# A change to a kernel

A Trainium2 kernel in raw Bass. Each change is traced through the code before it is run; then its result is given, and at the end why.

## The inputs

From the reference program:

~~~python
D_MODEL = 1024
BATCH = 1
SEQ = 512
DEPTH = 2
NSA_HEADS = 8
NSA_KV_HEADS = 2
NSA_GROUP = NSA_HEADS // NSA_KV_HEADS
HEAD_DIM = 64
ROPE_DIMS = HEAD_DIM // 4
ROPE_THETA = 500000.0
CMP_BLOCK = 32
CMP_STRIDE = 16
CMP_HIDDEN = 2 * HEAD_DIM
SLC_BLOCK = 64
SLC_TOPK = 16
WINDOW = 512
Q_BLOCK = 128
SLC_Q_CHUNK = 32
NSA_WIDTH = NSA_HEADS * HEAD_DIM
KV_WIDTH = NSA_KV_HEADS * HEAD_DIM
S5_WIDTH = 256
S5_GROUP_CH = 16
S5_GROUPS = S5_WIDTH // S5_GROUP_CH
S5_STATE = 64
N_BRANCHES = 2
N_EXPERT_GROUPS = 4
EXPERTS_PER_GROUP = 8
N_EXPERTS = N_EXPERT_GROUPS * EXPERTS_PER_GROUP
EXPERT_TOP_K = 2
EXPERT_FF = 512
MOE_BLOCK = 128
RMS_EPS = 1e-6
NEG_BIG = -1e30
IN_COLS = NSA_WIDTH + 6 * KV_WIDTH + 3 * NSA_HEADS + S5_WIDTH + N_BRANCHES * D_MODEL
kernel_name = 'hybrid_nsa_s5_hiermoe_trunk'
~~~

The reference program's inputs, by name, type and shape:

~~~text
x: float32 [1, 512, 1024]
positions: int32 [1, 512]
norm_mix: float32 [2, 1024]
norm_ffn: float32 [2, 1024]
w_in: float32 [2, 1024, 3608]
q_gain: float32 [2, 64]
k_gain: float32 [2, 64]
cmp_k_pos: float32 [2, 32, 64]
cmp_k_w1: float32 [2, 2048, 128]
cmp_k_w2: float32 [2, 128, 64]
cmp_v_pos: float32 [2, 32, 64]
cmp_v_w1: float32 [2, 2048, 128]
cmp_v_w2: float32 [2, 128, 64]
s5_a_re: float32 [2, 16, 64]
s5_a_im: float32 [2, 16, 64]
s5_log_dt: float32 [2, 16]
s5_b_re: float32 [2, 16, 64, 16]
s5_b_im: float32 [2, 16, 64, 16]
s5_c_re: float32 [2, 16, 16, 64]
s5_c_im: float32 [2, 16, 16, 64]
s5_d: float32 [2, 256]
s5_glu: float32 [2, 256, 512]
proj_nsa: float32 [2, 512, 1024]
proj_s5: float32 [2, 256, 1024]
w_out: float32 [2, 1024, 1024]
router_group: float32 [2, 1024, 4]
router_group_bias: float32 [2, 4]
router_expert: float32 [2, 1024, 32]
router_expert_bias: float32 [2, 32]
expert_gate: float32 [2, 32, 1024, 512]
expert_up: float32 [2, 32, 1024, 512]
expert_down: float32 [2, 32, 512, 1024]
~~~

## The kernel

This version passes the check below. Parts that the changes do not touch are left out, as marked.

~~~python
from contextlib import ExitStack
import numpy as np
import concourse.bass as bass
from concourse import mybir
F32 = mybir.dt.float32
I32 = mybir.dt.int32
ALU = mybir.AluOpType
ACT = mybir.ActivationFunctionType
AX = mybir.AxisListType
P = 128
D = 1024
S = 512
NT = S // P
KD = D // P
DEPTH = 2
HEADS = 8
KVH = 2
GRP = HEADS // KVH
DH = 64
HALF = 8
NCMP = 31
CSTR = 16
# ... lines 23 to 28 stand in the diff
CAP = 64
PAIRS = NE // 2
NR = 4 + NE
# ... lines 32 to 36 left out
TWO_PI = 2 * np.pi
# ... lines 38 to 42 left out
CHUNKS = ([("w_in", C_U, KD, CW), ("w_in", C_KC, KD, CW), ("w_in", C_Q, KD, CW), ("w_in", C_Q + CW, KD, CW),
           ("w_in", C_KS, KD, CW), ("w_in", C_KS + CW, KD, CW)]
          + [("w_in", C_GA + CW * j, KD, CW) for j in range(8)]
# ... lines 46 to 61 stand in the diff
UNITS = [(qt, j, br) for qt in range(NT) for j in range(KVH) for br in range(3)]
def key_tiles(unit):
    qt, j, br = unit
# ... lines 65 to 67 left out
def trunk(nc, a, out):
    with ExitStack() as ctx:
        def sb(name, shape, dt=F32):
            return ctx.enter_context(nc.sbuf_tensor(name, shape, dt))
        sems = []
        def sem(name, layer=True):
            s = ctx.enter_context(nc.semaphore(name))
            if layer:
                sems.append(s)
            return s
        x = sb("x", [P, NT, D])
        h = sb("h", [P, NT, D])
        hT = sb("hT", [P, KD, S])
# ... lines 81 to 85 left out
        def view(at_kb, *shape):
            n = int(np.prod(shape))
            v = arena[:, int(at_kb * KB):int(at_kb * KB) + n]
            names = "abcd"[:len(shape)]
            if len(shape) == 1:
                return v
            return v.rearrange(f"p ({' '.join(names)}) -> p {' '.join(names)}", **dict(zip(names, shape)))
        gate_w = [gate_a[:, :, :], view(0, KD, FF)]
        up_w = [view(16, KD, FF), view(32, KD, FF)]
        down_w = [view(48, KF, D), view(64, KF, D)]
        xrow = view(80, D)
        xg = view(88, KD, 2 * CAP)
        hid = view(97, FF)
        actT = view(84, KF, P)
        silu = view(86, FF)
        yslot = view(92, D)
        ytok = [view(4 * i, D) for i in range(2 * NT)]
        ring = [view(8 * i, KD * CW) for i in range(NRING)]
        gates = view(24, 16, S)
        qn = view(56, 2, 12 * DH)
        qT = view(62, GRP, S)
        kT = view(70, 2, S)
        k2 = view(74, 4, S)
        w1 = view(82, 2, 16, P)
        prob = view(74, 2, GRP, S)
        pT = view(90, 4, S)
# ... lines 112 to 124 stand in the diff
        sq = spare[:, 0:D]
# ... lines 126 to 133 stand in the diff
        w2 = view(109, 2, DH)
        rt = view(100, 8, NT, NE)
        member = view(104, NT, NE)
        lg = view(106, NT, NR)
        ident = sb("ident", [P, P])
        causal = sb("causal", [P, P])
        before = sb("before", [P, P])
# ... lines 141 to 158 left out
        k_gain = sb("k_gain", [P, DH])
        cpos = sb("cpos", [P, 2, CSTR])
        w_r = sb("w_r", [P, KD, NR])
# ... lines 162 to 170 stand in the diff
        hb = sb("hb", [P, 2])
        kcT = sb("kcT", [P, NCMP + 1])
        nmax = sb("nmax", [P, 2, GRP])
# ... lines 174 to 181 left out
        table = view(96, P + 1).bitcast(I32)
        slot_tok = view(96.75, 1).bitcast(I32)
        MAXR = S // CAP
        h_rows = nc.dram_tensor("h_rows", (S, D), F32, kind="Internal").ap()
        y_rows = nc.dram_tensor("y_rows", (PAIRS * P, D), F32, kind="Internal").ap()
        tab_rows = nc.dram_tensor("tab_rows", (P * MAXR * PAIRS, 1), I32, kind="Internal").ap()
        cnt = sb("cnt", [P, 10])
        rounds = sb("rounds", [P, 1], I32)
        bank = ctx.enter_context(nc.psum_tensor("bank", [P, 8, 512], F32))
# ... lines 191 to 200 left out
        s5_in = sem("s5_in")
# ... lines 202 to 206 left out
                norm[w, n] = sem(f"{w}_{n}")
        pj_done = sem("pj_done")
        pj_evac = sem("pj_evac")
# ... lines 210 to 223 stand in the diff
        qk_root = sem("qk_root")
        qk_ready = sem("qk_ready")
        kcn_ready = sem("kcn_ready")
# ... lines 227 to 268 left out
        w_round = sem("w_round")
        comb_step = sem("comb_step")
        y_tok = [sem(f"y_tok{i}") for i in range(2 * NT)]
# ... lines 272 to 278 stand in the diff
            if c < 14:
                return pj_done, GIDX[("gate", 2 * (c - 6) + 1)] + 1
            if c < 17:
# ... lines 282 to 290 left out
            def sync(self, n=None):
                self.eng.wait_ge(self.s, self.n if n is None else n)
            def do(self, ins):
                self(ins)
                self.sync()
        def wait_reg(eng, s, value):
            eng.wait_ge(s, value)
            eng.sem_inc(tick, 1)
# ... lines 299 to 301 left out
        def lay(name, l):
            ap = a[name]
            if len(ap.shape) == 2:
                return ap[bass.ds(l, 1), :].rearrange("o n -> (o n)")
            if len(ap.shape) == 3:
                return ap[bass.ds(l, 1), :, :].rearrange("o m n -> (o m) n")
            return ap[bass.ds(l, 1), :, :, :].rearrange("o g m n -> (o g) m n")
        block = ctx.enter_context(nc.Block())
        @block.gpsimd
        def _(pool):
# ... lines 312 to 335 left out
            with pool.Fori(0, DEPTH) as l:
# ... lines 337 to 376 left out
                pool.sem_inc(cleared, 1)
        @block.sync
        def _(sp):
            sp.dma_start(x[:, :, :], a["x"][0].rearrange("(t p) d -> p t d", p=P)).then_inc(x_in, 16)
            sp.wait_ge(dve_const, N_DVE_CONST)
# ... lines 382 to 386 left out
            with sp.Fori(0, DEPTH) as l:
                def small(s, dst, src):
                    sp.dma_start(dst, src, allow_slow_non_contiguous=True).then_inc(s, 16)
                def weights(c):
# ... lines 391 to 393 left out
                    dst = ring[c % NRING].rearrange("p (k n) -> p k n", k=k)
                    if name == "proj_nsa":
                        src = lay(name, l)[:, col:col + n].rearrange("(j g d) n -> j d g n", j=KVH, g=GRP)
                        for j in range(KVH):
                            for g in range(GRP):
                                sp.dma_start(dst[DH * j:DH * j + DH, g, :], src[j, :, g, :]).then_inc(ring_in[c % NRING], 16)
                    else:
                        src = lay(name, l)[:, col:col + n].rearrange("(k p) n -> p k n", p=P)
                        sp.dma_start(dst, src).then_inc(ring_in[c % NRING], 16)
                small(gain_in, g_mix[:, :], lay("norm_mix", l).rearrange("(k p) -> p k", p=P))
                small(gain_in, g_ffn[:, :], lay("norm_ffn", l).rearrange("(p k) -> p k", p=P))
                weights(0)
                for i, name in enumerate(("s5_a_re", "s5_a_im")):
                    small(s5_in, sa[:, i, :], lay(name, l).rearrange("(t g) n -> (g n) t", g=2))
                dts = lay("s5_log_dt", l).rearrange("(t g) -> g t", g=2)
                for g in range(2):
                    small(s5_in, sa[DH * g:DH * g + DH, 2, :], dts[g:g + 1, :].broadcast_to([DH, NST]))
                for i, name in enumerate(("s5_b_re", "s5_b_im")):
                    small(s5_in, sbm[:, i, :, :], lay(name, l).rearrange("(t g) n c -> (g n) t c", g=2))
                for i, name in enumerate(("s5_c_re", "s5_c_im")):
                    cv = lay(name, l).rearrange("(k j g) c n -> k j g c n", k=2, g=2)
                    for k in range(2):
                        for j in range(4):
# ... lines 417 to 423 stand in the diff
                        small(mix_in, w1[:, i, m:m + 8, :],
                              lay(f"cmp_{c}_w1", l).rearrange("(m p) n -> p m n", p=P)[:, m:m + 8, :])
                    small(mix_in, cpos[:, i, :], lay(f"cmp_{c}_pos", l).rearrange("(m e) d -> (e d) m", e=2))
                    small(mix_in, w2[:, i, :], lay(f"cmp_{c}_w2", l))
                small(mix_in, w_ng[:, :, :], lay("w_in", l)[:, C_G:C_G + 24].rearrange("(k p) n -> p k n", p=P))
                small(mix_in, q_gain[:, :], lay("q_gain", l).partition_broadcast(P))
                small(mix_in, k_gain[:, :], lay("k_gain", l).partition_broadcast(P))
                small(mix_in, w_r[:, :, 0:4], lay("router_group", l).rearrange("(p k) n -> p k n", p=P))
                small(mix_in, w_r[:, :, 4:NR], lay("router_expert", l).rearrange("(p k) n -> p k n", p=P))
                small(mix_in, b_r[:, 0:4], lay("router_group_bias", l).partition_broadcast(P))
                small(mix_in, b_r[:, 4:NR], lay("router_expert_bias", l).partition_broadcast(P))
                small(mix_in, w_glu, lay("s5_glu", l).rearrange("(k p) n -> p k n", p=P))
# ... lines 436 to 439 left out
                def load_pair(p, it):
                    for n in ("gate", "up", "down"):
                        for e in range(2):
                            row = (l * NE + p * 2 + e)
                            dst, free, landed = {"gate": (gate_w[e], gate_free, gate_in[e]),
                                                 "up": (up_w[e], up_free, up_in[e]),
                                                 "down": (down_w[e], down_free, down_in[e])}[n]
                            src = a["expert_" + n][bass.ds(row, 1), :, :].rearrange("o (p k) n -> p (o k) n", p=P)
                            if it is not None:
                                wait_reg(sp, free, it)
                            sp.dma_start(dst, src).then_inc(landed, 16)
# ... lines 451 to 465 left out
        def _(pe):
# ... lines 467 to 484 left out
            def group(g):
                i = GIDX[g]
                if i >= NBANK:
                    pe.wait_ge(pj_evac, i - NBANK + 1)
                b = bank[:, i % NBANK, :]
                kind = g[0]
# ... lines 491 to 508 left out
                elif kind == "hid":
                    pe.wait_ge(mix_in, N_MIX_IN)
                    pe.wait_ge(pj_evac, GIDX[("vc" if g[1] else "kc", 0)] + 1)
                    for hh in range(KVH):
                        src = k2[:, 2 * g[1] + hh, :]
# ... lines 514 to 517 left out
                elif kind == "cmp":
                    pe.wait_ge(pj_evac, GIDX[("hid", g[1])] + 1)
# ... lines 520 to 522 left out
                elif kind == "tq":
                    t = g[1]
                    pe.wait_ge(qk_ready, t + 1)
                    for k in range(GRP):
                        r = pe.transpose(b[:, P * k:P * k + P], qn[:, t % 2, P * k:P * k + P], ident[:, :])
                elif kind == "tk":
                    t = g[1]
                    for k in range(2):
                        r = pe.transpose(b[:, P * k:P * k + P], qn[:, t % 2, 512 + P * k:512 + P * k + P], ident[:, :])
                elif kind == "tkc":
                    pe.wait_ge(kcn_ready, 1)
                    r = pe.transpose(b[:, 0:NCMP], kcn[0:NCMP, :], ident[0:NCMP, 0:NCMP])
                elif kind == "z":
                    pe.wait_ge(gelu_done, 2)
                    m = g[1]
# ... lines 538 to 575 stand in the diff
                keys = kcT[:, 0:NCMP] if br == CMPB else kT[:, br - 1, 0:nk]
                for g in range(GRP):
                    if n:
                        pe.wait_ge(exp_done, GRP * (n - 1) + g + 1)
                    rows = slice(DH * j, DH * j + DH)
                    pe.matmul(bank[:, g, 0:nk], qT[rows, g, P * qt:P * qt + P], keys[rows, :], start=True, stop=False)
                    if br == CMPB:
                        r = pe.matmul(bank[:, g, 0:nk], ident[:, :], cmpmask[:, qt, 0:NCMP], start=False, stop=True)
                    else:
                        r = pe.matmul(bank[:, g, P * qt:nk], ident[:, :], causal[:, :], start=False, stop=True)
# ... lines 586 to 651 left out
            def experts():
# ... lines 653 to 668 left out
                with pe.Fori(0, nb) as b:
                    with pe.Fori(0, PAIRS) as p:
# ... lines 671 to 681 left out
                        for f in range(KF):
                            r = pe.transpose(bank[:, 6, P * f:P * f + P], hid[:, f:FF:KF], ident[:, :])
# ... lines 684 to 692 left out
            pe.wait_ge(pool_const, N_POOL)
            pe.wait_ge(dve_const, N_DVE_CONST)
            with pe.Fori(0, DEPTH) as l:
# ... lines 696 to 702 stand in the diff
                pe.wait_ge(pj_evac, len(GROUPS))
                scores(0)
                for n in range(len(UNITS)):
# ... lines 706 to 717 left out
        def _(act):
# ... lines 719 to 728 left out
            def evac(g):
                i = GIDX[g]
                act.wait_ge(pj_done, i + 1)
# ... lines 732 to 738 stand in the diff
                        rows = slice(DH * hh, DH * hh + DH)
                        act.activation(k2[0:DH, o + hh, :], b[rows, :], ACT.Copy)
                        r = act.activation(k2[DH:P, o + hh, 0:S - 1], b[rows, 1:S], ACT.Copy)
                elif kind == "tok":
                    r = act.activation(raw[:, g[2], CW * (g[1] - 2):CW * (g[1] - 1)], b[:, 0:CW], ACT.Copy)
                elif kind == "ng":
                    r = act.activation(gsig.rearrange("p t n -> p (t n)"), b[:, 0:24 * NT], ACT.Sigmoid)
                elif kind == "gate":
                    r = act.activation(gates[:, g[1], :], b, ACT.Sigmoid)
                elif kind == "hid":
                    act.activation(hb[:, g[1]:g[1] + 1], b[:, 2 * NCMP:2 * NCMP + 1], ACT.Copy).then_inc(act_chain, 1)
                    act.wait_ge(act_chain, g[1] + 1)
                    r = act.activation(gcmp[:, g[1], 0:2 * NCMP], b[:, 0:2 * NCMP], ACT.Gelu_apprx_tanh,
                                       bias=hb[:, g[1]:g[1] + 1])
                elif kind == "cmp":
                    r = act.activation((kcraw if g[1] == 0 else vcs)[0:NCMP, :], b[0:NCMP, 0:P], ACT.Copy)
                elif kind == "tq":
                    r = act.activation(qT[:, :, P * g[1]:P * g[1] + P], b.rearrange("p (g t) -> p g t", g=GRP), ACT.Copy)
                elif kind == "tk":
                    r = act.activation(kT[:, :, P * g[1]:P * g[1] + P],
                                       b[:, 0:2 * P].rearrange("p (g t) -> p g t", g=2), ACT.Copy)
# ... lines 760 to 766 left out
                r.then_inc(pj_evac, 1)
# ... lines 768 to 779 left out
            def evac_probs(n):
                qt, j, br = UNITS[n]
                w = NCMP if br == CMPB else P
                for kt in range(key_tiles(UNITS[n])):
# ... lines 784 to 789 left out
                    act.activation(pT[0:w, c % 4, :], bank[0:w, 4, :], ACT.Copy).then_inc(evac_act, 1)
                if br == WIN:
                    act.wait_ge(pv_done, first_tr(n + 1))
                    rows = slice(DH * j, DH * j + DH)
                    act.activation(oT[rows, :, P * qt:P * qt + P],
                                   bank[rows, 6 + (n // 3) % 2, :].rearrange("p (g t) -> p g t", g=GRP), ACT.Copy)\
# ... lines 796 to 800 left out
            with act.Fori(0, DEPTH) as l:
                sums("mix")
                act.wait_ge(s5_in, N_S5_IN)
                act.activation(s5v[:, 0, :], sa[:, 2, :], ACT.Exp).then_inc(s5_dt, 1)
                act.wait_ge(s5_ang, 1)
                act.activation(s5v[:, 4, :], s5v[:, 1, :], ACT.Exp).then_inc(s5_trig, 1)
                act.wait_ge(s5_ang, 3)
# ... lines 808 to 818 stand in the diff
                        act.activation(qstat[:, 2, :], qstat[:, 1, :], ACT.Sqrt).then_inc(qk_root, 1)
                exps(0)
                for n in range(len(UNITS)):
# ... lines 822 to 832 left out
                nb = act.value_load(rounds[0:1, 0:1], min_val=1, max_val=S // CAP)
                act.sem_inc(y_ready, 1)
                act.sem_inc(y_out, 16)
                with act.Fori(0, nb) as b:
                    wait_reg(act, combined, b + 1)
                    with act.Fori(0, PAIRS) as p:
# ... lines 839 to 842 left out
                        act.activation(actT.rearrange("p a b -> p (a b)"), bank[:, 6, :], ACT.Copy).then_inc(at_ready, 1)
# ... lines 844 to 846 left out
                        act.activation(yslot[:, 512:1024], bank[:, 5, :], ACT.Copy).then_inc(y_ready, 1)
                        dst = y_rows.rearrange("(i p) d -> i p d", p=P)[bass.ds(p, 1), :, :].rearrange("o p d -> (o p) d")
                        wait_reg(act, y_ready, it + 2)
                        act.dma_start(dst, yslot).then_inc(y_out, 16)
                close_layer(act, l)
        @block.vector
        def _(dve):
            TT, TS, STT = dve.tensor_tensor, dve.tensor_scalar, dve.scalar_tensor_tensor
            def bc(ap, n):
                shape = list(ap.shape)
                return ap.unsqueeze(len(shape)).broadcast_to(shape + [n])
            def mid(ap, n):
                p, m = ap.shape
                return ap.unsqueeze(1).broadcast_to([p, n, m])
            def reduce_angle(link, src, k, sin_in, cos_in, last):
                link.do(TS(k, src, 1.0 / TWO_PI, ROUND, ALU.mult, ALU.add))
                link.do(TS(k, k, ROUND, None, ALU.subtract))
                link.do(STT(sin_in, k, -PI_1, src, ALU.mult, ALU.add))
                link.do(STT(sin_in, k, -PI_2, sin_in, ALU.mult, ALU.add))
                link.do(STT(sin_in, k, -PI_3, sin_in, ALU.mult, ALU.add))
                link.do(TS(cos_in, sin_in, np.pi / 2, None, ALU.add))
                link.do(TS(k, cos_in, float(np.pi), TWO_PI, ALU.is_gt, ALU.mult))
# ... lines 869 to 875 stand in the diff
            for i in range(HALF):
                m = dve.memset(invf[:, i:i + 1], float(inv[i]))
            m.then_inc(dve_const, 1)
# ... lines 879 to 889 left out
            dve.wait_ge(dve_const, N_DVE_CONST)
# ... lines 891 to 893 left out
            link0.do(TT(ang[:, :, :], bc(posf[:, :], HALF), mid(invf[:, :], 5), ALU.mult))
# ... lines 895 to 897 left out
            with dve.Fori(0, DEPTH) as l:
                link = Chain(dve, dve_chain)
                do = link.do
                def normalise(which, gain):
                    dve.wait_ge(norm[which, "sums"], NT)
                    TS(stat[:, 1, :], stat[:, 0, :], 1.0 / D, EPS, ALU.mult, ALU.add).then_inc(norm[which, "mean"], 1)
                    dve.wait_ge(norm[which, "root"], 1)
                    do(dve.reciprocal(stat[:, 0, :], stat[:, 2, :]))
                    for t in range(NT):
                        src = x[:, t, :]
                        if which == "ffn":
                            src = src.rearrange("p (q k) -> p k q", k=KD)
                        TS(h[:, t, :].rearrange("p (k q) -> p k q", k=KD) if which == "ffn" else h[:, t, :],
                           src, stat[:, 0, t:t + 1], None, ALU.mult).then_inc(norm[which, "h"], 1)
                    dve.wait_ge(gain_in, 32)
                    for i in range(2 * NT):
                        t, q = i // 2, i % 2
                        dve.wait_ge(norm[which, "tr"], i + 1)
                        TT(hT[:, 4 * q:4 * q + 4, P * t:P * t + P], bank[:, i % 4, :].rearrange("p (k t) -> p k t", k=4),
                           bc(gain[:, 4 * q:4 * q + 4], P), ALU.mult).then_inc(norm[which, "hT"], 1)
                normalise("mix", g_mix)
                v = lambda i: s5v[:, i, :]
                DT, LD, SIN, COSI, MAG, SN, CS, LRE, T0, T1, T2, DEN, FRE, FIM, ANG, KK = range(16)
                dve.wait_ge(s5_in, N_S5_IN)
                do(TS(v(LRE), sa[:, 0, :], -1e-4, None, ALU.min))
                dve.wait_ge(s5_dt, 1)
                TT(v(LD), v(LRE), v(DT), ALU.mult).then_inc(s5_ang, 1)
# ... lines 925 to 943 stand in the diff
                for i, (f, m) in enumerate(((FRE, 0), (FIM, 1), (FRE, 1), (FIM, 0))):
                    do(TT(bbt[:, i, :, :], bc(v(f), SCH), sbm[:, m, :, :], ALU.mult))
# ... lines 946 to 1005 stand in the diff
                        do(TT(sq[:, :], raw[:, t, :], raw[:, t, :], ALU.mult))
                        do(dve.tensor_reduce(qstat[:, 0, 16 * t:16 * t + 16],
# ... lines 1008 to 1011 left out
                    TS(qstat[:, 1, :], qstat[:, 0, :], 1.0 / DH, EPS, ALU.mult, ALU.add).then_inc(qk_mean, 1)
                def rope(X, n, rows, col):
                    x1, x2 = X[:, :, 0:HALF], X[:, :, HALF:2 * HALF]
                    c, s = mid(cost[rows, col, :], n), mid(sint[rows, col, :], n)
                    for i, (u, w) in enumerate(((x1, c), (x2, s), (x2, c), (x1, s))):
                        link(TT(rtmp[rows, i, 0:n, :], u, w, ALU.mult))
                    link.sync()
                    r1 = TT(x1, rtmp[rows, 0, 0:n, :], rtmp[rows, 1, 0:n, :], ALU.subtract)
                    r2 = TT(x2, rtmp[rows, 2, 0:n, :], rtmp[rows, 3, 0:n, :], ALU.add)
                    return r1, r2
                def norm_qk(t):
                    if t >= 2:
                        dve.wait_ge(pj_done, GIDX[("tk", t - 2)] + 1)
# ... lines 1025 to 1027 left out
                    for hh in range(2):
                        link(TT(Q.rearrange("p (g h d) -> p h g d", g=GRP, h=2)[:, hh],
                                raw[:, t, 256 * hh:256 * hh + 256].rearrange("p (g d) -> p g d", d=DH),
                                bc(r[:, 4 * hh:4 * hh + 4], DH), ALU.mult))
                        link(TT(K[:, P * hh:P * hh + P].rearrange("p (g d) -> p g d", d=DH),
                                raw[:, t, 512 + 256 * hh:640 + 256 * hh].rearrange("p (g d) -> p g d", d=DH),
                                bc(r[:, 8 + 4 * hh:10 + 4 * hh], DH), ALU.mult))
                    link.sync()
                    Q3 = Q.rearrange("p (g d) -> p g d", d=DH)
                    K3 = K.rearrange("p (g d) -> p g d", d=DH)
                    link(TT(Q3, Q3, mid(q_gain[:, :], 8), ALU.mult))
                    do(TT(K3, K3, mid(k_gain[:, :], 4), ALU.mult))
# ... lines 1040 to 1054 stand in the diff
                for t in range(NT):
                    norm_qk(t)
                K3 = kcn[0:NCMP, :].rearrange("p (g d) -> p g d", d=DH)
                do(TT(K3, kcraw[0:NCMP, :].rearrange("p (g d) -> p g d", d=DH), bc(qstat[0:NCMP, 0, 64:66], DH), ALU.mult))
                do(TT(K3, K3, mid(k_gain[0:NCMP, :], 2), ALU.mult))
                r1, r2 = rope(K3, 2, slice(0, NCMP), NT)
                link(r1)
                r2.then_inc(kcn_ready, 1)
                dve.wait_ge(pj_evac, GIDX[("z", 3)] + 1)
                for m in range(2):
                    TT(sT[:, m, :], zval[:, m, :], zsig[:, m, :], ALU.mult).then_inc(sT_ready, 1)
                def maxima(n):
                    qt, j, br = UNITS[n]
                    nk = NCMP if br == CMPB else P * (qt + 1)
                    for g in range(GRP):
                        dve.wait_ge(score_done, GRP * n + g + 1)
                        do(dve.tensor_reduce(nmax[:, n % 2, g:g + 1], bank[:, g, 0:nk], AX.X, ALU.max))
                        TS(nbias[:, n % 2, g:g + 1], nmax[:, n % 2, g:g + 1], -SCALE, None, ALU.mult)\
                            .then_inc(max_ready, 1)
                def weigh(n):
# ... lines 1075 to 1083 left out
                    for g in range(GRP):
                        pr = prob[:, n % 2, g, 0:nk]
                        TS(pr, pr, s[:, g:g + 1], None, ALU.mult).then_inc(p_ready, 1)
# ... lines 1087 to 1128 left out
                TT(R(6, 4), gl, bc(V(0), 4), ALU.subtract).then_inc(r_exp_in, 1)
# ... lines 1130 to 1145 left out
                TT(V(6), V(3), V(2), ALU.subtract).then_inc(r_exp_in, 1)
# ... lines 1147 to 1178 left out
                dve.sem_inc(xg_ready, 1)
                dve.sem_inc(combined, 1)
# ... lines 1181 to 1183 left out
                def gain_rows(q):
                    TT(xg[:, 4 * q:4 * q + 4, :], bank[:, q, :].rearrange("p (k c) -> p k c", k=4),
                       bc(g_ffn[:, 4 * q:4 * q + 4], P), ALU.mult).then_inc(xg_ready, 1)
# ... lines 1187 to 1189 left out
                with dve.Fori(0, nb) as b:
                    with dve.Fori(0, PAIRS) as p:
# ... lines 1192 to 1194 left out
                        TT(hid, silu, bank[:, 3, :], ALU.mult).then_inc(act_ready, 1)
# ... lines 1196 to 1208 left out
                    TS(place[:, ROUND_, :, :], place[:, ROUND_, :, :], 1.0, None, ALU.subtract).then_inc(w_round, 1)
                    wait_reg(dve, comb_step, b * 8 + 8)
                    wait_reg(dve, w_round, b * 2 + 2)
                    dve.sem_inc(combined, 1)
# ... lines 1213 to 1234 left out
~~~

## The check

Each version is built for the chip and then run in the instruction-level simulator with its race detector on. The run must end, and the outputs must be finite and agree with the reference within bounds. A version can fail by a data race, a semaphore race, a deadlock, NaN or inf, wrong values, a read of memory that it has not written, or a refusal by the build. The simulator fills memory that was never written with NaN and refuses most reads of bytes that still belong to an earlier tile.

## Change 1, to the kernel above

~~~diff
--- before.py
+++ after.py
@@ -23,6 +23,9 @@
 CBLK = 32
 NST = 8
 SCH = 16
+S5L = 4
+S5J = S // S5L
+CH = 2 * SCH
 NE = 32
 FF = 512
 KF = FF // P
@@ -46,16 +49,14 @@
           + [("proj_s5", 0, 2, D), ("proj_nsa", 0, 4, 512), ("proj_nsa", 512, 4, 512)]
           + [("w_out", CW * j, KD, CW) for j in range(4)])
 NRING = 3
-SEQ = [("u", 0), ("u", 1), ("s5t", 0), ("bu", 0), ("kc", 0), ("vc", 0), ("bu", 1), ("hid", 0), ("hid", 1)]
-SEQ += [("tok", 2, t) for t in range(NT)] + [("y", 0), ("bu", 2)]
-SEQ += [("tok", 3, t) for t in range(NT)] + [("cmp", 0), ("cmp", 1), ("y", 1), ("bu", 3)]
-SEQ += [("tok", 4, t) for t in range(NT)] + [("y", 2), ("bu", 4)]
-SEQ += [("tok", 5, t) for t in range(NT)] + [("ng", 0), ("y", 3), ("bu", 5)]
-SEQ += [("gate", 0), ("gate", 1), ("gate", 2), ("y", 4), ("bu", 6), ("gate", 3), ("gate", 4), ("gate", 5), ("y", 5), ("bu", 7)]
-SEQ += [("gate", 6), ("gate", 7), ("gate", 8), ("y", 6), ("gate", 9), ("gate", 10), ("gate", 11), ("y", 7)]
-SEQ += [("gate", i) for i in range(12, 16)] + [("z", m) for m in range(4)]
+SEQ = [("u", 0), ("u", 1), ("s5c", 0), ("kc", 0), ("vc", 0), ("hid", 0), ("hid", 1), ("s5l", 0)]
+SEQ += [("tok", 2, t) for t in range(NT)] + [("s5k", 0)]
+SEQ += [("tok", 3, t) for t in range(NT)] + [("cmp", 0), ("cmp", 1)]
+SEQ += [("tok", 4, t) for t in range(NT)] + [("tok", 5, t) for t in range(NT)] + [("ng", 0), ("s5v", 0)]
+SEQ += [("gate", i) for i in range(6)] + [("s5y", 0)]
+SEQ += [("gate", i) for i in range(6, 16)] + [("z", m) for m in range(4)]
 SEQ += [x for t in range(NT) for x in (("tq", t), ("tk", t))] + [("tkc", 0)]
-GROUPS = [s for s in SEQ if s[0] not in ("s5t", "bu", "y")]
+GROUPS = [s for s in SEQ if s[0][:2] != "s5"]
 GIDX = {g: i for i, g in enumerate(GROUPS)}
 NBANK = 4
 CMPB, SLC, WIN = range(3)
@@ -112,13 +113,16 @@
         zval = view(74, 2, S)
         zsig = view(78, 2, S)
         oT = view(98, GRP, S)
-        s5out = view(98, 2, 2, S)
-        uT = view(110, 2, S)
-        sT = uT
+        lb = view(98, 2, NST, S5L, CH)
+        s5x = view(98, 2, NST, S5J)
+        s5in = view(24, 2, NST, P)
+        s5out = view(32, 2, NST, S5L, CH)
+        s5w = [view(40 + 4 * i, NST, S5J) for i in range(4)]
+        us5 = view(110, NST, S5J)
+        sT = view(110, 2, S)
         kcraw, kcn, vcs = (view(106 + i / 2, P) for i in range(3))
         gcmp = view(107.5, 2, 64)
-        PAD = 256
-        scanbuf = view(114, 4, PAD + S)
+        rot_c, rot_s, decay = (view(114 + 4 * i, NST, S5J) for i in range(3))
         gT = view(126, 2, S)
         junk = view(126, D)
         spare = gate_a[:, :, :].rearrange("p k n -> p (k n)")
@@ -126,8 +130,9 @@
         w_glu = spare[:, D:2 * D].rearrange("p (k n) -> p k n", k=2)
         bbt = spare[:, 2 * D:2 * D + 512].rearrange("p (i t c) -> p i t c", i=4, t=NST)
         sbm = spare[:, 2 * D + 512:2 * D + 768].rearrange("p (i t c) -> p i t c", i=2, t=NST)
-        bT, cT = (spare[:, 2 * D + 768 + 512 * i:2 * D + 1280 + 512 * i].rearrange("p (i k n) -> p i k n", i=2, k=2)
-                  for i in range(2))
+        toep = spare[:, 0:D].rearrange("p (t i c) -> p t i c", t=NST, i=S5L)
+        cT = spare[:, 2 * D + 768:2 * D + 1280].rearrange("p (i k n) -> p i k n", i=2, k=2)
+        dmat = spare[:, 2 * D + 1280:2 * D + 1536].rearrange("p (t c) -> p t c", t=NST)
         rtmp = spare[:, 2 * D:2 * D + 384].rearrange("p (i g d) -> p i g d", i=4, g=12)
         gsig = spare[:, 3840:3840 + 24 * NT].rearrange("p (t n) -> p t n", t=NT)
         w_ng = view(108, KD, 24)
@@ -162,9 +167,10 @@
         b_r = sb("b_r", [P, NR])
         sa = sb("sa", [P, 3, NST])
         scm = sb("scm", [P, 2, 2, P])
-        sd = sb("sd", [P, 2])
+        sd = sb("sd", [P, NST])
         s5v = sb("s5v", [P, 24, NST])
-        pw = sb("pw", [P, 9, 3, NST])
+        pw = sb("pw", [P, 3, NST, S5L + 1])
+        turnv = sb("turnv", [P, 2, 8, NST])
         bbw = sb("bbw", [P, 2, NST, 2 * SCH])
         stat = sb("stat", [P, 3, 4])
         qstat = sb("qstat", [P, 3, 66])
@@ -210,14 +216,14 @@
         s5_dt = sem("s5_dt")
         s5_ang = sem("s5_ang")
         s5_trig = sem("s5_trig")
-        bb_ready = sem("bb_ready")
+        lb_ready = sem("lb_ready")
         s5_tr = sem("s5_tr")
         s5_mat = sem("s5_mat")
-        bu_done = sem("bu_done")
-        bu_copied = sem("bu_copied")
-        scan_done = sem("scan_done")
+        taps_done = sem("taps_done")
+        taps_ready = sem("taps_ready")
+        chunk_done = sem("chunk_done")
+        states_ready = sem("states_ready")
         y_done = sem("y_done")
-        ypre_ready = sem("ypre_ready")
         gelu_done = sem("gelu_done")
         sT_ready = sem("sT_ready")
         qk_mean = sem("qk_mean")
@@ -272,7 +278,7 @@
         act_chain = sem("act_chain")
         dve_chain = sem("dve_chain")
         N_POOL = 13
-        N_DVE_CONST = 9
+        N_DVE_CONST = 8
         def last_use(c):
             if c < 6:
                 return pj_done, GIDX[[("u", 1), ("vc", 0)][c] if c < 2 else ("tok", c, NT - 1)] + 1
@@ -417,7 +423,7 @@
                             for g in range(2):
                                 r = 32 * j + SCH * g
                                 small(s5_in, scm[r:r + SCH, i, k, DH * g:DH * g + DH], cv[k, j, g])
-                small(s5_in, sd[:, :], lay("s5_d", l).rearrange("(k p) -> p k", p=P))
+                small(s5_in, sd[0:CH, :], lay("s5_d", l).rearrange("(t c) -> c t", c=CH))
                 weights(1)
                 for i, c in enumerate("kv"):
                     for m in range(0, CSTR, 8):
@@ -538,38 +544,49 @@
                     r = mm(b, [(w_glu[:, k, P * m:P * m + P], gT[:, k, :]) for k in range(2)])
                 r.then_inc(pj_done, 1)
             def s5_step(g):
-                kind, t = g
-                if kind == "s5t":
-                    pe.wait_ge(bb_ready, 4)
+                kind = g[0]
+                if kind == "s5c":
                     pe.wait_ge(s5_in, N_S5_IN)
                     for i in range(2):
                         for k in range(2):
                             c = P * (2 * i + k)
-                            pe.transpose(bank[:, 4, c:c + P],
-                                         bbw[:, i, 4 * k:4 * k + 4, :].rearrange("p a b -> p (a b)"), ident[:, :])
+                            r = pe.transpose(bank[:, 4, c:c + P], scm[:, i, k, :], ident[:, :])
+                    r.then_inc(s5_tr, 1)
+                elif kind == "s5l":
+                    pe.wait_ge(lb_ready, 1)
                     for i in range(2):
                         for k in range(2):
-                            c = P * (2 * i + k)
-                            r = pe.transpose(bank[:, 5, c:c + P], scm[:, i, k, :], ident[:, :])
-                    r.then_inc(s5_tr, 1)
-                    return
-                k, r0 = t // 4, 32 * (t % 4)
-                if kind == "bu":
-                    if t == 0:
-                        pe.wait_ge(s5_mat, 3)
-                        pe.wait_ge(pj_evac, 2)
-                    else:
-                        pe.wait_ge(bu_copied, t)
+                            for j in range(4):
+                                r = pe.transpose(bank[:, 4 + 2 * i + k, P * j:P * j + P],
+                                                 lb[:, i, 4 * k + j, :, :].rearrange("p a b -> p (a b)"), ident[:, :])
+                            r.then_inc(s5_tr, 1)
+                elif kind == "s5k":
+                    pe.wait_ge(s5_mat, 2)
+                    for t in range(NST):
+                        for i in range(2):
+                            r = pe.matmul(bank[:, 4, CH * t:CH * t + CH],
+                                          lb[:, i, t, :, :].rearrange("p a b -> p (a b)"),
+                                          cT[:, i, t // 4, CH * (t % 4):CH * (t % 4) + CH], start=(i == 0), stop=(i == 1))
+                    r.then_inc(taps_done, 1)
+                elif kind == "s5v":
+                    pe.wait_ge(s5_mat, 5)
+                    pe.wait_ge(taps_ready, 10)
+                    pe.wait_ge(pj_evac, GIDX[("u", 1)] + 1)
                     for i in range(2):
-                        r = pe.matmul(bank[:, 4 + i, :], bT[r0:r0 + 32, i, k, :], uT[r0:r0 + 32, k, :],
-                                      start=True, stop=True, tile_position=(r0, 0))
-                    r.then_inc(bu_done, 1)
+                        for t in range(NST):
+                            r = pe.matmul(bank[:, 4 + 2 * i + t // 4, P * (t % 4):P * (t % 4) + P], s5in[:, i, t, :],
+                                          us5[:, t, :], start=True, stop=True)
+                    r.then_inc(chunk_done, 1)
                 else:
-                    pe.wait_ge(scan_done, t + 1)
-                    for i in range(2):
-                        r = pe.matmul(bank[r0:r0 + 32, 6 + k, :], cT[:, i, k, r0:r0 + 32], s5out[:, t % 2, i, :],
-                                      start=(i == 0), stop=(i == 1))
-                    r.then_inc(y_done, 1)
+                    pe.wait_ge(states_ready, 2)
+                    for t in range(NST):
+                        dst = bank[:, 4 + t // 4, P * (t % 4):P * (t % 4) + P]
+                        pe.matmul(dst, toep[:, t, :, :].rearrange("p a b -> p (a b)"), us5[:, t, :], start=True, stop=False)
+                        for i in range(2):
+                            r = pe.matmul(dst, s5out[:, i, t, :, :].rearrange("p a b -> p (a b)"), s5x[:, i, t, :],
+                                          start=False, stop=(i == 1))
+                        if t % 4 == 3:
+                            r.then_inc(y_done, 1)
             def scores(n):
                 qt, j, br = UNITS[n]
                 nk = NCMP if br == CMPB else P * (qt + 1)
@@ -696,7 +713,7 @@
                 turn("mix")
                 pe.wait_ge(norm["mix", "hT"], 8)
                 for g in SEQ:
-                    if g[0] in ("s5t", "bu", "y"):
+                    if g[0][:2] == "s5":
                         s5_step(g)
                     else:
                         group(g)
@@ -732,7 +749,10 @@
                 b = bank[:, i % NBANK, :]
                 kind = g[0]
                 if kind == "u":
-                    r = act.activation(uT[:, g[1], :], b, ACT.Copy)
+                    for j in range(4):
+                        for i in range(S5L):
+                            r = act.activation(us5[CH * (S5L - 1 - i):CH * (S5L - i), 4 * g[1] + j, :],
+                                               b[CH * j:CH * j + CH, i:S:S5L], ACT.Copy)
                 elif kind in ("kc", "vc"):
                     o = 2 * (kind == "vc")
                     for hh in range(KVH):
@@ -808,11 +828,19 @@
                 act.activation(s5v[:, 5, :], s5v[:, 2, :], ACT.Sin).then_inc(s5_trig, 1)
                 act.activation(s5v[:, 6, :], s5v[:, 3, :], ACT.Sin).then_inc(s5_trig, 1)
                 act.wait_ge(norm["mix", "tr"], 8)
-                for g in GROUPS:
-                    if g == ("z", 0):
-                        for k in range(2):
-                            act.wait_ge(ypre_ready, k + 1)
-                            act.activation(gT[:, k, :], gT[:, k, :], ACT.Gelu_apprx_tanh).then_inc(gelu_done, 1)
+                for g in SEQ:
+                    if g[0] == "s5y":
+                        for t in range(NST):
+                            k, j = t // 4, t % 4
+                            if j == 0:
+                                act.wait_ge(y_done, k + 1)
+                            for i in range(S5L):
+                                r = act.activation(gT[CH * j:CH * j + CH, k, i:S:S5L],
+                                                   bank[CH * i:CH * i + CH, 4 + k, P * j:P * j + P], ACT.Gelu_apprx_tanh)
+                            if j == 3:
+                                r.then_inc(gelu_done, 1)
+                    if g[0][:2] == "s5":
+                        continue
                     evac(g)
                     if g == ("gate", 3):
                         act.wait_ge(qk_mean, 1)
@@ -869,7 +897,7 @@
                 link.do(TT(cos_in, cos_in, k, ALU.subtract))
                 TS(cos_in, cos_in, PI_MAX, -PI_MAX, ALU.min, ALU.max).then_inc(last, 1)
                 TS(sin_in, sin_in, PI_MAX, -PI_MAX, ALU.min, ALU.max).then_inc(last, 1)
-            for tile in (scm[:, :, :, :], bbw[:, :, :, :], scanbuf):
+            for tile in (scm[:, :, :, :], bbw[:, :, :, :]):
                 dve.memset(tile, 0.0).then_inc(dve_const, 1)
             dve.memset(pos_i[:, :], 0).then_inc(dve_const, 1)
             inv = (np.float32(500000.0) ** (-np.arange(0, 16, 2, dtype=np.float32) / np.float32(16)))
@@ -925,19 +953,19 @@
                 do(TT(v(ANG), sa[:, 1, :], v(DT), ALU.mult))
                 reduce_angle(link, v(ANG), v(KK), v(SIN), v(COSI), s5_ang)
                 dve.wait_ge(s5_trig, 3)
-                pre, pim, nim = (lambda k: pw[:, k, 0, :]), (lambda k: pw[:, k, 1, :]), (lambda k: pw[:, k, 2, :])
-                do(TT(pre(0), v(MAG), v(CS), ALU.mult))
-                do(TT(pim(0), v(MAG), v(SN), ALU.mult))
+                pr, pi, pn = pw[:, 0], pw[:, 1], pw[:, 2]
+                do(TT(pr[:, :, 1], v(MAG), v(CS), ALU.mult))
+                do(TT(pi[:, :, 1], v(MAG), v(SN), ALU.mult))
                 do(TT(v(T0), v(LRE), v(LRE), ALU.mult))
                 do(TT(v(T1), sa[:, 1, :], sa[:, 1, :], ALU.mult))
                 do(TT(v(DEN), v(T0), v(T1), ALU.add))
                 do(dve.reciprocal(v(DEN), v(DEN)))
-                do(TS(v(T2), pre(0), 1.0, None, ALU.subtract))
+                do(TS(v(T2), pr[:, :, 1], 1.0, None, ALU.subtract))
                 do(TT(v(T0), v(T2), v(LRE), ALU.mult))
-                do(TT(v(T1), pim(0), sa[:, 1, :], ALU.mult))
+                do(TT(v(T1), pi[:, :, 1], sa[:, 1, :], ALU.mult))
                 do(TT(v(T0), v(T0), v(T1), ALU.add))
                 do(TT(v(FRE), v(T0), v(DEN), ALU.mult))
-                do(TT(v(T0), pim(0), v(LRE), ALU.mult))
+                do(TT(v(T0), pi[:, :, 1], v(LRE), ALU.mult))
                 do(TT(v(T1), v(T2), sa[:, 1, :], ALU.mult))
                 do(TT(v(T0), v(T0), v(T1), ALU.subtract))
                 do(TT(v(FIM), v(T0), v(DEN), ALU.mult))
@@ -946,60 +974,117 @@
                 for i, op in ((0, ALU.subtract), (1, ALU.add)):
                     for g in range(2):
                         rows = slice(DH * g, DH * g + DH)
-                        TT(bbw[rows, i, :, SCH * g:SCH * g + SCH], bbt[rows, 2 * i, :, :], bbt[rows, 2 * i + 1, :, :],
-                           op).then_inc(bb_ready, 1)
+                        link(TT(bbw[rows, i, :, SCH * g:SCH * g + SCH], bbt[rows, 2 * i, :, :], bbt[rows, 2 * i + 1, :, :], op))
+                link.sync()
+                def spread(ap, n):
+                    p, m, q = ap.shape
+                    return ap.unsqueeze(2).broadcast_to([p, m, n, q])
+                def complex_product(dst_re, dst_im, a_re, a_im, b_re, b_im, tmp):
+                    link(TT(tmp[0], a_re, b_re, ALU.mult))
+                    link(TT(tmp[1], a_im, b_im, ALU.mult))
+                    link(TT(tmp[2], a_re, b_im, ALU.mult))
+                    n = link(TT(tmp[3], a_im, b_re, ALU.mult))
+                    link.sync(n)
+                    r = TT(dst_re, tmp[0], tmp[1], ALU.subtract)
+                    return r, lambda: TT(dst_im, tmp[2], tmp[3], ALU.add)
+                do(TT(v(T0), pr[:, :, 1], pr[:, :, 1], ALU.mult))
+                do(TT(v(T1), pi[:, :, 1], pi[:, :, 1], ALU.mult))
+                do(TT(pr[:, :, 2], v(T0), v(T1), ALU.subtract))
+                do(TT(v(T2), pr[:, :, 1], pi[:, :, 1], ALU.mult))
+                do(TS(pi[:, :, 2], v(T2), 2.0, None, ALU.mult))
+                small_tmp = [s5v[:, 16 + 2 * i:18 + 2 * i, :].rearrange("p a b -> p (a b)").rearrange("p (a b) -> p a b", b=2)
+                             for i in range(4)]
+                r, r2 = complex_product(pr[:, :, 3:5], pi[:, :, 3:5], pr[:, :, 1:3], pi[:, :, 1:3],
+                                        bc(pr[:, :, 2], 2), bc(pi[:, :, 2], 2), small_tmp)
+                link(r)
+                do(r2())
+                do(TS(pn[:, :, 1:5], pi[:, :, 1:5], -1.0, None, ALU.mult))
+                wide = [w.rearrange("p t j -> p (t j)").rearrange("p (t i c) -> p t i c", t=NST, i=S5L) for w in s5w]
+                cut3 = [w[:, :, 0:S5L - 1, :] for w in wide]
+                link(dve.tensor_copy(lb[:, :, :, 0, :], bbw[:, :, :, :]))
+                r, r2 = complex_product(lb[:, 0, :, 1:S5L, :], lb[:, 1, :, 1:S5L, :],
+                                        spread(bbw[:, 0], S5L - 1), spread(bbw[:, 1], S5L - 1),
+                                        bc(pr[:, :, 1:S5L], CH), bc(pi[:, :, 1:S5L], CH), cut3)
+                link(r)
+                do(r2())
+                dve.sem_inc(lb_ready, 1)
                 dve.wait_ge(s5_tr, 1)
-                dve.tensor_copy(bT[:, :, :, :].rearrange("p a b c -> p (a b c)"), bank[:, 4, :]).then_inc(s5_mat, 1)
-                dve.tensor_copy(cT[:, 0, :, :].rearrange("p b c -> p (b c)"), bank[:, 5, 0:2 * P]).then_inc(s5_mat, 1)
-                TS(cT[:, 1, :, :].rearrange("p b c -> p (b c)"), bank[:, 5, 2 * P:4 * P], -1.0, None, ALU.mult)\
+                dve.tensor_copy(cT[:, 0, :, :].rearrange("p b c -> p (b c)"), bank[:, 4, 0:2 * P]).then_inc(s5_mat, 1)
+                TS(cT[:, 1, :, :].rearrange("p b c -> p (b c)"), bank[:, 4, 2 * P:4 * P], -1.0, None, ALU.mult)\
                     .then_inc(s5_mat, 1)
-                for k in range(9):
-                    do(TS(nim(k), pim(k), -1.0, None, ALU.mult))
-                    if k < 8:
-                        do(TT(v(T0), pre(k), pre(k), ALU.mult))
-                        do(TT(v(T1), pim(k), pim(k), ALU.mult))
-                        do(TT(pre(k + 1), v(T0), v(T1), ALU.subtract))
-                        do(TT(v(T2), pre(k), pim(k), ALU.mult))
-                        do(TS(pim(k + 1), v(T2), 2.0, None, ALU.mult))
-                def scan(T):
-                    A = [scanbuf[:, 0, :], scanbuf[:, 1, :]]
-                    B = [scanbuf[:, 2, :], scanbuf[:, 3, :]]
-                    if T:
-                        dve.wait_ge(scan_done, T)
-                    dve.wait_ge(bu_done, T + 1)
-                    for i in range(2):
-                        r = dve.tensor_copy(A[i][:, PAD:PAD + S], bank[:, 4 + i, :])
-                        if i == 0:
-                            last = [link(r), 0]
-                        else:
-                            r.then_inc(bu_copied, 1)
-                    for k in range(9):
-                        sh = 1 << k
-                        src = A if k % 2 == 0 else B
-                        ar, ai, ni = (pw[:, k, i, T:T + 1] for i in range(3))
-                        cur = [s[:, PAD:PAD + S] for s in src]
-                        old = [s[:, PAD - sh:PAD + S - sh] for s in src]
-                        if k == 8:
-                            dst = [s5out[:, T % 2, i, :] for i in range(2)]
-                            if T >= 2:
-                                dve.wait_ge(y_done, T - 1)
-                        else:
-                            dst = [s[:, PAD:PAD + S] for s in (B if k % 2 == 0 else A)]
-                        if k == 0:
-                            dve.wait_ge(bu_copied, T + 1)
-                        else:
-                            link.sync(last[1])
-                        n0 = link(STT(dst[0], old[0], ar, cur[0], ALU.mult, ALU.add))
-                        n1 = link(STT(dst[1], old[1], ar, cur[1], ALU.mult, ALU.add))
-                        link.sync(n0)
-                        r = STT(dst[0], old[1], ni, dst[0], ALU.mult, ALU.add)
-                        last[0] = link(r)
-                        link.sync(n1)
-                        r = STT(dst[1], old[0], ai, dst[1], ALU.mult, ALU.add)
-                        if k == 8:
-                            r.then_inc(scan_done, 1)
-                        else:
-                            last[1] = link(r)
+                dve.wait_ge(s5_mat, 2)
+                c_re, c_im = (spread(cT[:, i].rearrange("p k (j c) -> p (k j) c", c=CH), S5L) for i in range(2))
+                for i, (x1, x2) in enumerate(((pr, pi), (pn, pr))):
+                    link(TT(wide[0], c_re, bc(x1[:, :, 1:5], CH), ALU.mult))
+                    do(TT(wide[1], c_im, bc(x2[:, :, 1:5], CH), ALU.mult))
+                    do(TT(s5out[:, i], wide[0], wide[1], ALU.add))
+                link(dve.memset(toep, 0.0))
+                link(TT(dmat[0:CH], ident[0:CH, 0:CH].unsqueeze(1).broadcast_to([CH, NST, CH]), bc(sd[0:CH, :], CH), ALU.mult))
+                for i in range(2):
+                    for k in range(2):
+                        dve.wait_ge(s5_tr, 2 + 2 * i + k)
+                        dve.tensor_copy(s5in[:, i, 4 * k:4 * k + 4, :].rearrange("p t n -> p (t n)"), bank[:, 4 + 2 * i + k, :])\
+                           .then_inc(s5_mat, 1)
+                do(TT(v(T0), v(MAG), v(MAG), ALU.mult))
+                do(TT(v(T0), v(T0), v(T0), ALU.mult))
+                link(dve.tensor_copy(decay[:, :, 1:S5J], bc(v(T0), S5J - 1)))
+                link(dve.memset(decay[:, :, 0:1], 0.0))
+                link(dve.memset(rot_c[:, :, 0:1], 1.0))
+                link(dve.memset(rot_s[:, :, 0:1], 0.0))
+                tc, ts = (lambda k: turnv[:, 0, k, :]), (lambda k: turnv[:, 1, k, :])
+                do(TT(v(T1), v(CS), v(CS), ALU.mult))
+                do(TT(v(T2), v(SN), v(SN), ALU.mult))
+                do(TT(v(T1), v(T1), v(T2), ALU.add))
+                do(TS(v(T1), v(T1), -0.5, 1.5, ALU.mult, ALU.add))
+                link(TT(tc(0), v(CS), v(T1), ALU.mult))
+                do(TT(ts(0), v(SN), v(T1), ALU.mult))
+                def double(k, src):
+                    link(TT(v(T1), ts(src), ts(src), ALU.mult))
+                    do(STT(ts(k), tc(src), 2.0, ts(src), ALU.mult, ALU.mult))
+                    do(TS(tc(k), v(T1), -2.0, 1.0, ALU.mult, ALU.add))
+                double(7, 0)
+                double(0, 7)
+                for k in range(7):
+                    m = 1 << k
+                    tmp = [w[:, :, 0:m] for w in s5w]
+                    r, r2 = complex_product(rot_c[:, :, m:2 * m], rot_s[:, :, m:2 * m], rot_c[:, :, 0:m], rot_s[:, :, 0:m],
+                                            bc(tc(k), m), bc(ts(k), m), tmp)
+                    link(r)
+                    do(r2())
+                    if k < 6:
+                        double(k + 1, k)
+                dve.wait_ge(taps_done, 1)
+                for i in range(S5L):
+                    for b in range(i, S5L):
+                        d = b - i
+                        dst = toep[CH * (S5L - 1 - i):CH * (S5L - i), :, b, :]
+                        src = bank[CH * d:CH * d + CH, 4, 0:NST * CH].rearrange("p (t c) -> p t c", t=NST)
+                        r = TT(dst, src, dmat[0:CH], ALU.add) if d == 0 else dve.tensor_copy(dst, src)
+                        r.then_inc(taps_ready, 1)
+                def chunk_scan():
+                    dve.wait_ge(chunk_done, 1)
+                    w = [x.rearrange("p t j -> p (t j)") for x in s5w]
+                    vr, vi = (bank[:, 4 + 2 * i:6 + 2 * i, :].rearrange("p b n -> p (b n)") for i in range(2))
+                    rc, rs_ = (x.rearrange("p t j -> p (t j)") for x in (rot_c, rot_s))
+                    dec = decay.rearrange("p t j -> p (t j)")
+                    link(TT(w[0], vr, rc, ALU.mult))
+                    link(TT(w[1], vi, rs_, ALU.mult))
+                    link(TT(w[2], vi, rc, ALU.mult))
+                    do(TT(w[3], vr, rs_, ALU.mult))
+                    link(TT(w[0], w[0], w[1], ALU.add))
+                    do(TT(w[2], w[2], w[3], ALU.subtract))
+                    link(dve.tensor_tensor_scan(w[1], dec, w[0], 0.0, ALU.mult, ALU.add))
+                    do(dve.tensor_tensor_scan(w[3], dec, w[2], 0.0, ALU.mult, ALU.add))
+                    link(dve.memset(s5x[:, :, :, 0:1], 0.0))
+                    link(TT(w[0], w[1], rc, ALU.mult))
+                    link(TT(w[2], w[3], rs_, ALU.mult))
+                    link.sync()
+                    n = S5J - 1
+                    TT(s5x[:, 0, :, 1:S5J], s5w[0][:, :, 0:n], s5w[2][:, :, 0:n], ALU.subtract).then_inc(states_ready, 1)
+                    dve.wait_ge(states_ready, 1)
+                    link(TT(w[0], w[3], rc, ALU.mult))
+                    do(TT(w[2], w[1], rs_, ALU.mult))
+                    TT(s5x[:, 1, :, 1:S5J], s5w[0][:, :, 0:n], s5w[2][:, :, 0:n], ALU.add).then_inc(states_ready, 1)
                 def sums_qk():
                     dve.wait_ge(pj_evac, GIDX[("ng", 0)] + 1)
                     for t in range(NT):
@@ -1040,15 +1125,9 @@
                     r1, r2 = rope(qn[:, t % 2, :].rearrange("p (g d) -> p g d", d=DH), 12, slice(0, P), t)
                     link(r1)
                     r2.then_inc(qk_ready, 1)
-                for T in range(6):
-                    scan(T)
+                chunk_scan()
+                dve.wait_ge(y_done, 2)
                 sums_qk()
-                for T in range(6, NST):
-                    scan(T)
-                for k in range(2):
-                    dve.wait_ge(y_done, 4 * k + 4)
-                    STT(gT[:, k, :], uT[:, k, :], sd[:, k:k + 1], bank[:, 6 + k, :], ALU.mult, ALU.add)\
-                        .then_inc(ypre_ready, 1)
                 dve.wait_ge(qk_root, 1)
                 do(dve.reciprocal(qstat[:, 0, :], qstat[:, 2, :]))
                 dve.wait_ge(mix_in, N_MIX_IN)
~~~

### Trace

1. Hunks in order.
 - Constants S5L=4, S5J=128, CH=32 are added. SEQ drops s5t/bu/y and gains s5c, s5l, s5k, s5v, s5y.
 - Arena views are remapped: lb and s5x at 98, s5in 24, s5out 32, s5w 40 to 56, us5/sT 110, rotations and decay 114 to 126. toep, cT and dmat go in spare. The shapes of sd, pw and turnv change.
 - Semaphores lb_ready, taps_done, taps_ready, chunk_done and states_ready replace the bu and scan ones. N_DVE_CONST goes from 9 to 8.
 - The sync engine's load of sd is reshaped.
 - PE's s5_step is rewritten over banks 4 to 7.
 - ACT evacuates u into us5 in strided form, and s5y straight into gT.
 - Vector gets new powers, lb, cT, s5out, s5in, rotations, taps and a chunk scan. sums_qk moves behind `dve.wait_ge(y_done, 2)`.

2. Constants. The memset loop had three tiles and now has two, so one increment fewer gives 8. The `sd` load remains one DMA, so the s5_in total is unchanged. For `(t c) -> c t` with c=32, S5_WIDTH 256 gives t=8=NST, matching `sd[0:CH, :]`.

3. Space. With 256 floats per KiB, lb is 2·8·4·32 = 2048 floats, KiB 98 to 106, just below kcraw at 106. s5x has the same size and place. s5in takes 24 to 32, s5out 32 to 40, and each s5w takes 4 KiB up to 56. rot_c, rot_s and decay fill 114 to 126, and gT begins at 126. In spare, toep is 0 to 1024, w_glu 1024 to 2048, bbt to 2560, sbm to 2816, cT to 3328, dmat to 3584, gsig from 3840. There is no overlap among values live together there: sq shares toep but is written by sums_qk, after `y_done, 2`.

4. Does gates (KiB 24 to 56) destroy s5in or s5out? Gate i sits at 24+2i. Gates 0 to 3 cover s5in, and s5v reads s5in on PE before the gate matmuls. The Trainium skill's TensorE page says matmuls start and complete in program order, so pj_done of gate 0 follows s5v's reads. Gates 4 and 5 cover KiB 32 to 36, half of s5out, and PE reads s5out in s5y, after gate 5 in SEQ. That looks like an overwrite. ACT, however, runs `if g == ("gate", 3): act.wait_ge(qk_mean, 1)` before evacuating gate 4. The qk_mean increment comes from sums_qk, which follows `dve.wait_ge(y_done, 2)`, incremented at t=7 of s5y. Gate 4's write therefore follows all reads of s5out.

5. Does that chain deadlock? PE must reach s5y while ACT is held after gate 3. Gate 5 at index i needs pj_evac ≥ i-3, which is the evacuation of gate 1; it happened. s5y needs only `states_ready, 2`, from chunk_scan, which needs `chunk_done, 1`, from s5v, earlier on PE. No cycle there.

6. u to us5. `b[CH*j:CH*j+CH, i:S:S5L]` is 32 partitions by 128 columns, into partitions 32·(3-i), tile 4·g[1]+j. All start partitions are multiples of 32. s5v waits for `GIDX[("u", 1)] + 1`. ACT reads PSUM and writes SBUF, which is legal.

7. Tap copies. i from 0 to 3 and b from i to 3 make 4+3+2+1 = 10 increments, as `taps_ready, 10` expects. For d=0 the inputs are PSUM rows 0 to 31 and dmat rows 0 to 31. Only one tensor input is PSUM. In chunk_scan vr and vi are each paired with an SBUF operand, also legal.

8. s5x overwrites lb. s5k reads lb, and Vector writes s5x only after `chunk_done`, incremented by s5v behind s5k on PE. Closed.

9. Bank 4, first use. PE s5c transposes scm with `pe.transpose(bank[:, 4, c:c + P], ...)` for c = 0, 128, 256, 384, filling the 2 KiB, then `r.then_inc(s5_tr, 1)`. Vector's order is:
 - `do(r2())`, then `dve.sem_inc(lb_ready, 1)`
 - `dve.wait_ge(s5_tr, 1)`
 - `dve.tensor_copy(cT[:, 0, ...], bank[:, 4, 0:2 * P]).then_inc(s5_mat, 1)`
 - `TS(cT[:, 1, ...], bank[:, 4, 2 * P:4 * P], -1.0, ...)` with s5_mat to 2.

10. PE's s5l is `pe.wait_ge(lb_ready, 1)` and then, at i=0, k=0, j=0, `pe.transpose(bank[:, 4 + 2 * i + k, P * j:P * j + P], lb...)`, which is bank 4, columns 0 to 127. Does any wait put this after Vector's two reads of bank 4? lb_ready is incremented before those reads. On PE, `s5_mat, 2` is waited for only in s5k, which is later. Between s5c and s5l PE runs kc, vc, hid 0 and hid 1; the printed waits there are on mix_in and pj_evac, which ACT increments and which do not depend on the cT copies. The omitted lines of group() belong to unchanged projection code; nothing printed there refers to s5_mat. Nothing orders the transpose behind the copies.

11. By hand: s5_tr=1 early. PE may sit at lb_ready while Vector finishes its long power and lb chain. At lb_ready=1 PE writes bank 4 just as Vector reads columns 0 to 255, then 256 to 511, of the same bank in all quadrants. The old contents, the transposed C, can be replaced by transposed lb. The Trainium skill's PSUM page says a TensorE write and a VectorE read of one bank and quadrant at once collide, with no arbitration.

12. Bank 4, second use. Vector's first s5in copy (i=0, k=0) reads `bank[:, 4 + 2 * i + k, :]` = bank 4, raising s5_mat to 3. PE's s5k waits only `s5_mat, 2`, then writes bank 4, columns 0 to 255. The tok groups between bring no wait on that copy. On Vector that copy comes behind the s5out products, so s5k can readily arrive first. This is a second unordered pair.

13. Remaining count. s5_mat ends at 2+4 = 6 and s5v waits for 5. The last copy (bank 7) precedes the tap copies on Vector, whose queue the skill describes as strict FIFO, and s5v also waits for `taps_ready, 10`. This is weaker than an exact count, but the later wait stands behind it.

14. Weighing. The gates overlap and the s5y chain close through qk_mean. The bank 4 pairs in steps 10 and 12 do not close. The first one met is s5l's transposes against Vector's cT copies, unordered on every schedule, so a race detector should report it whether or not the values survive. Wrong values could follow, but later. The forecast is a data race on PSUM bank 4.

Verdict before the run: it fails with a data race (chance of passing: 5 in 100).

### Result

The version failed with a data race.

~~~text
PsumBankConflict: PSUM bank conflict (core 0): PE WRITE(bank) and the earlier DVE READ(bank) both use PSUM bank 4, partitions 0-31, and nothing orders them: the earlier instruction is DVE instruction #168 and engine PE is only synchronized with DVE instructions through #166.
Prior Instruction I-3465 : DVE TensorScalarPtr out=[dt.float32@gate_a_set+3072:[[4096, 128], [1, 256]]] in=[dt.float32@bank_set+2304:[[4096, 128], [1, 256]], -1] op0=AluOpType.mult reverse0=False op1=AluOpType.bypass reverse1=False apply_transpose=False is_tensor_scalar_addr=False is_scalar_tensor_tensor=False is_tensor_tensor_scan=False negate_second_output=False  update:S[s5_mat]++1
Current Instruction I-970 :  PE Matmult wait:S[lb_ready]>=1 out=[dt.float32@bank_set+2048:[[4096, 128], [1, 128]]] in=[dt.float32@ident_set:[[128, 128], [1, 128]], dt.float32@arena_set+25088:[[33280, 128], [1, 128]]] start_tensor_calc=True stop_tensor_calc=True is_transpose=True tile_size=(128, 128) tile_position=(0, 0) 
~~~

## Trying a fix

Steps 9 and 10 found it: the message's PE Matmult waiting for `lb_ready` is the first `s5l` transpose, and DVE #168 is the negating cT copy of bank 4. Step 12 names the same slip before `s5k`; step 13 notes that `s5v` waits for one `s5in` copy too few.

~~~diff
--- before.py
+++ after.py
@@ -555,4 +555,5 @@
                 elif kind == "s5l":
                     pe.wait_ge(lb_ready, 1)
+                    pe.wait_ge(s5_mat, 2)
                     for i in range(2):
                         for k in range(2):
@@ -562,5 +563,5 @@
                             r.then_inc(s5_tr, 1)
                 elif kind == "s5k":
-                    pe.wait_ge(s5_mat, 2)
+                    pe.wait_ge(s5_mat, 3)
                     for t in range(NST):
                         for i in range(2):
@@ -570,5 +571,5 @@
                     r.then_inc(taps_done, 1)
                 elif kind == "s5v":
-                    pe.wait_ge(s5_mat, 5)
+                    pe.wait_ge(s5_mat, 6)
                     pe.wait_ge(taps_ready, 10)
                     pe.wait_ge(pj_evac, GIDX[("u", 1)] + 1)
~~~

Counts 2, 3 and 6 put each of these PE writes behind the earlier cT and `s5in` copies out of its bank. No cycle arises: the cT copies need only `s5_tr` 1 from `s5c`, and the `s5in` copies need 2 to 5 from `s5l`, all issued earlier on PE. Six increments exist, so the last count is reachable. The remaining risk is a fault that the stop hid, in the unexecuted scan, its values or arena reuse in left-out lines; this looks smaller than the chance of passing. Chance of passing: 82 in 100.

The patched version passed the check.

The run confirms that the three waits together satisfy the check with outputs in bounds; it tests no hunk alone, and the patched version was not run on a chip. The patch cures both bank 4 pairs. It gives up the overlap of the "s5l" transposes with the cT copies, into banks 5 to 7 as well. Raising `lb_ready` after Vector's own `dve.wait_ge(s5_mat, 2)` would also have ordered "s5l".

## Why change 1 failed

The Trainium skill's PSUM page has PSUM guarded by bank and quadrant, not by address, so disjoint columns do not excuse a TensorE write beside a Vector read. In the kernel before the change, the matmuls into banks 4 and 5 at `t == 0` waited for `s5_mat, 3`, behind all three readers.

On a chip, such an overlap raises `PSUM_COLLISION` and corrupts reads; the transposed C could also be overwritten before it is read.

The trace in hindsight. Steps 9 to 11 decided it, and they hold on that pair. Two side remarks need correction: step 10 reads as if ACT increments both `mix_in` and `pj_evac`, but `mix_in` is raised by the sync engine's DMAs, and step 1 lists `turnv` among changed shapes, though the diff adds it as a new tensor. Neither bears on the forecast. The second pair, of step 12, is not in the message; the code shows it, and the patched version orders it by `s5_mat, 3`. Step 13 rests on queue order between the bank 7 copy and the tap copies. The patched version waits for 6, and no run shows whether 5 would have been reported. Step 10 notes that part of `group()` is left out; PE being synchronized only through #166 confirms that no hidden wait covers the reads. The step 4, 5 and 8 arguments on gates, `qk_mean` and `s5x` agree with the patched version's pass, in the simulator only.

To carry over. When a change reuses one PSUM bank for successive stages, check that each new TensorE write is ordered, by its own wait or through a chain of waits, after every earlier Vector or Scalar access to the bank in the quadrants that it writes, including accesses to columns the write does not touch. A semaphore raised for the operand in SBUF, as `lb_ready` is, does not cover reads issued after it.
